# A change to a kernel

A Trainium2 kernel in Tile. Each change is traced through the code before it is run; then its result is given, and at the end why.

## The inputs

From the reference program:

~~~python
D_MODEL = 1024
BATCH = 1
SEQ = 512
DEPTH = 1
SSM_GROUP_CH = 16
SSM_WIDTH = D_MODEL // 2
SSM_GROUPS = SSM_WIDTH // SSM_GROUP_CH
SSM_STATE = 64
DT_MIN = 1e-3
DT_MAX = 1e-1
GMLP_WIDTH = D_MODEL // 2
GMLP_HEADS = 8
GMLP_HEAD_DIM = GMLP_WIDTH // GMLP_HEADS
CHUNK = 128
PROJ_WIDTH = SSM_WIDTH + 2 * GMLP_WIDTH + 2 * D_MODEL
N_EXPERTS = 32
TOP_K = 4
D_EXPERT = D_MODEL
SWIGLU_LIMIT = 7.0
SWIGLU_ALPHA = 1.702
ROUTE_BLOCK = 128
N_MOD = 6
EPS = 1e-6
kernel_name = 'hybrid_s5_gmlp_moe_block'
_first_inputs = setup_inputs
_narrow_inputs = setup_inputs
~~~

The reference program's inputs, by name, type and shape:

~~~text
x: float32 [1, 512, 1024]
c: float32 [1, 1024]
ada_w: float32 [1, 1024, 6144]
ada_b: float32 [1, 6144]
norm1_g: float32 [1, 1024]
w_in: float32 [1, 1024, 3584]
ssm_a_re: float32 [1, 32, 64]
ssm_a_im: float32 [1, 32, 64]
ssm_log_dt: float32 [1, 32]
ssm_b_re: float32 [1, 32, 64, 16]
ssm_b_im: float32 [1, 32, 64, 16]
ssm_c_re: float32 [1, 32, 16, 64]
ssm_c_im: float32 [1, 32, 16, 64]
ssm_d: float32 [1, 512]
ssm_glu_w: float32 [1, 512, 512]
ssm_glu_b: float32 [1, 512]
w_branch_a: float32 [1, 512, 1024]
gmlp_ln_g: float32 [1, 512]
gmlp_ln_b: float32 [1, 512]
gmlp_ws: float32 [1, 8, 128, 128]
gmlp_bs: float32 [1, 8, 128]
w_branch_b: float32 [1, 512, 1024]
w_out: float32 [1, 1024, 1024]
norm2_g: float32 [1, 1024]
router_w: float32 [1, 1024, 32]
router_b: float32 [1, 32]
moe_w_in: float32 [1, 32, 1024, 2048]
moe_b_in: float32 [1, 32, 2048]
moe_w_out: float32 [1, 32, 1024, 1024]
moe_b_out: float32 [1, 32, 1024]
final_g: float32 [1024]
~~~

## The kernel

This version passes the check below. Parts that the changes do not touch are left out, as marked.

~~~python
import math
from contextlib import ExitStack, nullcontext
import concourse.bass as bass
import concourse.tile as tile
from concourse import mybir
from concourse.bass import ds
from concourse._compat import with_exitstack
F32 = mybir.dt.float32
F32R = mybir.dt.float32r
BF16 = mybir.dt.bfloat16
I32 = mybir.dt.int32
U32 = mybir.dt.uint32
AF = mybir.ActivationFunctionType
OP = mybir.AluOpType
MAGIC = 12582912.0
TWO_PI_A = 6.28125
TWO_PI_B = 0.0019350051879882812
TWO_PI_C = 2.0 * math.pi - TWO_PI_A - TWO_PI_B
INV_TWO_PI = 1.0 / (2.0 * math.pi)
LN2_A = 0.693359375
LN2_B = math.log(2.0) - LN2_A
EPS = 1e-6
RSQRT_MAGIC = 1597463007.0
S, D = 512, 1024
NE, TOPK, DE = 32, 4, 1024
SLOT = 32
LAST = 384
NBMAX = S // SLOT
LIMIT, ALPHA = 7.0, 1.702
def dap(src, offset, dims):
    return bass.AP(tensor=src.tensor, offset=src.offset + offset, ap=dims)
@with_exitstack
def tile_hybrid_block(ctx: ExitStack, tc: tile.TileContext, x, c, ada_w, ada_b, norm1_g, w_in,
                      ssm_a_re, ssm_a_im, ssm_log_dt, ssm_b_re, ssm_b_im, ssm_c_re, ssm_c_im,
                      ssm_d, ssm_glu_w, ssm_glu_b, w_branch_a, gmlp_ln_g, gmlp_ln_b, gmlp_ws,
                      gmlp_bs, w_branch_b, w_out, norm2_g, router_w, router_b, moe_w_in,
                      moe_b_in, moe_w_out, moe_b_out, final_g, out, dbg=None, upto=99, nh=20, n_exp=NE, pf=(8, 8, 8, 10, 12)):
    nc = tc.nc
    v, sc, pe, gp = nc.vector, nc.scalar, nc.tensor, nc.gpsimd
    PS = bass.MemoryType.PSUM
    const = ctx.enter_context(tc.tile_pool(name="const", bufs=1))
    big = ctx.enter_context(tc.tile_pool(name="big", bufs=nh))
    dram = ctx.enter_context(tc.tile_pool(name="dram", bufs=1, space=bass.MemoryType.DRAM))
    front = ExitStack()
    sm = front.enter_context(tc.tile_pool(name="sm", bufs=1))
    sst = ExitStack()
    ssm = sst.enter_context(tc.tile_pool(name="ssm", bufs=1, side="right"))
    wst = ExitStack()
    wsp = wst.enter_context(tc.tile_pool(name="wsp", bufs=3))
    psg = front.enter_context(tc.tile_pool(name="psg", bufs=4, space=PS))
    psm = front.enter_context(tc.tile_pool(name="psm", bufs=4, space=PS))
    def H(shape, dt=F32, name="h"):
        return big.tile(shape, dt, tag="H", name=name)
    def G():
        return psg.tile([128, 512], F32, tag="g", name="g")
    def M():
        return psm.tile([128, 512], F32, tag="m", name="m")
    def dump(name, ap):
        if dbg is not None and name in dbg:
            gp.dma_start(dbg[name], ap)
    jp = sm.tile([128, 128], I32, name="jp")
    gp.iota(jp, pattern=[[1, 128]], base=0, channel_multiplier=-1)
    ident = const.tile([128, 128], F32, name="ident")
    v.tensor_scalar(ident, jp, 0.0, None, op0=OP.is_equal)
    halfpi = const.tile([128, 1], F32, name="halfpi")
    v.memset(halfpi, math.pi / 2)
    iota_c = sm.tile([128, 128], F32, name="iota_c")
    gp.iota(iota_c, pattern=[[1, 128]], base=0, channel_multiplier=0,
            allow_small_or_imprecise_dtypes=True)
    ET = mybir.EngineType
    ordered = tc.manual_schedule(engines={ET.PE, ET.DVE, ET.Activation, ET.Pool})
    ordered.__enter__()
    sy = nc.sync
    rt, sml = ssm.tile([128, 128], F32, name="rt"), ssm.tile([128, 34], F32, name="sml")
    rows, cR = sm.tile([64, 128], F32, name="rows"), sm.tile([8, 128], F32, name="cR")
# ... lines 76 to 86 left out
    def quarter_rows(src, offset):
        t = wsp.tile([128, 256], F32, tag="rb", bufs=3, name="rb")
        gp.dma_start(t, dap(src, offset, [[256, 4], [0, 32], [1, 256]]))
        return t
    def ada_load(vec):
        t = []
        for kk in range(4):
            w = H([128, 2, 1024], name="adaw")
            sy.dma_start(w, dap(ada_w, 2 * kk * 128 * 6144 + vec * 1024,
                                [[6144, 128], [128 * 6144, 2], [1, 1024]]))
            t.append(w)
        return t
    def wload(src, width, k0, col):
        w = H([128, 4, 512], name="wraw")
        sy.dma_start(w, dap(src, k0 * 128 * width + col, [[width, 128], [128 * width, 4], [1, 512]]))
        return w
    def wloads(src, width, K, col):
        return [wload(src, width, k0, col) for k0 in range(0, K, 4)]
# ... lines 105 to 130 left out
    def rsqrt_steps(dst, ms, pool, n):
        t = pool.tile([128, n], F32, tag="rs_t", bufs=2, name="rs_t")
        u = pool.tile([128, n], F32, tag="rs_u", bufs=2, name="rs_u")
        yield v.tensor_scalar(t, ms, EPS, None, op0=OP.add)
        yield v.tensor_scalar(dst.bitcast(I32), t.bitcast(I32), -0.5, RSQRT_MAGIC, op0=OP.mult, op1=OP.add)
        for _ in range(3):
            yield v.tensor_mul(u, dst, dst)
            yield v.tensor_mul(u, u, t)
            yield v.tensor_scalar(u, u, -0.5, 1.5, op0=OP.mult, op1=OP.add)
            yield v.tensor_mul(dst, dst, u)
    def rsqrt_of(dst, ms, pool, n):
        for _ in rsqrt_steps(dst, ms, pool, n):
            pass
    def split(dst_hi, dst_lo, src, lo=v):
        sc.activation(dst_hi, src, AF.Copy)
        lo.tensor_sub(dst_lo, src, dst_hi)
    later = []
    class Later:
        def __init__(self, engine):
            self.engine = engine
        def __getattr__(self, op):
            return lambda *a, **k: later.append(lambda: getattr(self.engine, op)(*a, **k))
    lv, ls = Later(v), Later(sc)
    def later_run(n):
        for f in later[:n]:
            f()
        del later[:n]
    def tt(shape, name):
        return ssm.tile([128] + list(shape), F32, name=name)
# ... lines 160 to 165 left out
    cT = sm.tile([128, 8], F32, name="cT")
    sc.activation(cT, cps[:, 0:8], AF.Silu)
    vecs = sm.tile([128, 36], F32, name="vecs")
    b0_c, b1_c, g1_c = vecs[:, 0:8], vecs[:, 8:16], vecs[:, 16:24]
    glu_bc, bs_c = vecs[:, 24:28], vecs[:, 28:36]
    are, aim = cols[:, 0:16], cols[:, 16:32]
# ... lines 172 to 186 left out
    ki = ssm.tile([128, 16], I32, name="ki")
# ... lines 188 to 193 left out
    def reduce_angle(dst, src, kt):
        lv.tensor_scalar(kt, src, INV_TWO_PI, MAGIC, op0=OP.mult, op1=OP.add)
        lv.tensor_scalar(kt, kt, MAGIC, None, op0=OP.subtract)
        lv.scalar_tensor_tensor(dst, kt, -TWO_PI_A, src, op0=OP.mult, op1=OP.add)
        lv.scalar_tensor_tensor(dst, kt, -TWO_PI_B, dst, op0=OP.mult, op1=OP.add)
        lv.scalar_tensor_tensor(dst, kt, -TWO_PI_C, dst, op0=OP.mult, op1=OP.add)
        lv.tensor_scalar(dst, dst, -math.pi, math.pi, op0=OP.max, op1=OP.min)
# ... lines 201 to 217 left out
    LB = tt([2, 4, 16], "LB")
    LC = tt([2, 4, 16], "LC")
# ... lines 220 to 223 left out
    def cmul(dr, di, ar, ai, br, bi, p, q):
        lv.tensor_mul(p, ar, br)
        lv.tensor_mul(q, ai, bi)
        lv.tensor_sub(dr, p, q)
        lv.tensor_mul(p, ar, bi)
        lv.tensor_mul(q, ai, br)
        lv.tensor_add(di, p, q)
# ... lines 231 to 253 left out
    CB = tt([2, 4, 16], "CB")
# ... lines 255 to 268 left out
    ssq8, ssq = sm.tile([128, 2, 4], F32, name="ssq8"), sm.tile([128, 4], F32, name="ssq")
# ... lines 270 to 274 left out
    cTr = sm.tile([128, 8, 32], F32, name="cTr")
# ... lines 276 to 278 left out
    rstd1 = sm.tile([128, 4], F32, name="rstd1")
# ... lines 280 to 288 left out
    def ada_vec(vec, w):
        ps = M()
        for k in range(8):
            for q in range(4):
                pe.matmul(ps[32 * q:32 * q + 32, 0:256], cTr[:, k, :],
                          w[k // 2][:, k % 2, 256 * q:256 * q + 256], start=(k == 0), stop=(k == 7))
        return ps
    def to_cols(row, name):
        ps = M()
        for j in range(2):
            pe.transpose(ps[:, 128 * j:128 * j + 128], row[:, 128 * j:128 * j + 128], ident)
        col = sm.tile([128, 8], F32, name=name)
        v.tensor_copy(col.rearrange("p (q j) -> p q j", j=2),
                      ps[:, 0:256].rearrange("p (j q r) -> p q j r", j=2, q=4)[:, :, :, 0])
        return col
    splits, split_done = [], [0]
    def product(acts, channel_major, evac, raws, lo=gp):
        P = dict(acts=acts, cm=channel_major, evac=evac, ws={}, base=len(splits), n=len(acts) // 2)
        for kp in range(P["n"]):
            splits.append((P, kp, raws[kp // 2][:, 2 * (kp % 2):2 * (kp % 2) + 2, :], lo))
        return P
    def split_to(n):
        for P, kp, raw, lo in splits[split_done[0]:n]:
            whi = wsp.tile([128, 2, 512], F32R, tag="whi", name="whi")
            wlo = wsp.tile([128, 2, 512], F32R, tag="wlo", name="wlo")
            split(whi, wlo, raw, lo)
            P["ws"][kp] = (whi, wlo)
        split_done[0] = max(split_done[0], min(n, len(splits)))
# ... lines 317 to 330 left out
    def step(P, kp, ahead=2, bank=G):
        if kp == 0:
            P["ps"] = [bank() for _ in range(4)]
        split_to(P["base"] + kp + 1 + ahead)
        for m in range(4):
            block(P, kp, m)
    def steps(P, ahead=2, bank=G):
        for kp in range(P["n"]):
            step(P, kp, ahead, bank)
    def expand(dre, dim, coef, xre, xim, tmp, k0, neg):
        def cc(i):
            return coef[:, i, :, k0:k0 + 4].rearrange("p t k -> p k t").unsqueeze(3).to_broadcast([128, 4, 4, 16])
        def xx(a_):
            return a_[:, k0:k0 + 4].unsqueeze(2).to_broadcast([128, 4, 4, 16])
# ... lines 345 to 352 left out
        else:
            v.tensor_add(im, im, p)
        for d, s_ in ((dre, re), (dim, im)):
            for g in range(2):
                dv = d.rearrange("p k (t g h) -> p k t g h", t=4, g=2)
                sc.activation(dv[64 * g:64 * g + 64, :, :, g, :], s_[64 * g:64 * g + 64], AF.Copy)
    def operators_b(qd):
        expand(Be[qd][0], Be[qd][1], CB, bre, bim, ex[qd][:, 1], 4 * qd, False)
    def transposed_b(qd):
        for a_ in range(2):
            ps = M()
            for j in range(4):
                pe.transpose(ps[:, 128 * j:128 * j + 128], Be[qd][a_][:, j], ident)
            sc.activation(BT[a_][:, 4 * qd:4 * qd + 4].rearrange("p a b -> p (a b)"), ps, AF.Copy)
    def t2(shape=(128, 512), name="t2"):
        return wsp.tile(list(shape), F32, tag="t2", bufs=2, name=name)
# ... lines 369 to 371 left out
    us = dram.tile([512, 4, 128], F32, name="us")
    zs = dram.tile([128, 16, 128], F32, name="zs")
    uT = []
    def evac_u(m, ps):
        if m == 0:
            uT.append(H([128, 4, 4, 128], name="uT"))
        sc.activation(uT[0][:, m], ps.rearrange("p (c t) -> p t c", t=4), AF.Copy)
        if m % 2:
            nc.scalar.dma_start(us[128 * m - 128:128 * m + 128].rearrange("(m p) t c -> p m t c", p=128),
                                uT[0][:, m - 1:m + 1])
# ... lines 382 to 385 left out
    a1, sh1 = sm.tile([128, 8], F32, name="a1"), sm.tile([128, 8], F32, name="sh1")
# ... lines 387 to 406 left out
    def h_in(k):
        hps[k] = ps = M()
        for i in range(4):
            pe.transpose(ps[:, 128 * i:128 * i + 128], xt[i // 2][:, i % 2, 128 * k:128 * k + 128], ident)
    def h_low():
        if low[0]:
            v.tensor_sub(*low[0])
        low[0] = None
    def h_out(k):
        h32 = t2(name="h32")
        v.tensor_scalar(h32, hps[k], a1[:, k:k + 1], sh1[:, k:k + 1], op0=OP.mult, op1=OP.add)
        sc.activation(hT[k][0], h32, AF.Copy)
        h_low()
        low[0] = (hT[k][1], h32, hT[k][0])
# ... lines 421 to 452 left out
    BT = [H([128, 16, 128], name="BT") for _ in range(2)]
# ... lines 454 to 489 left out
    CC = [H([128, 16, 128], name="CC") for _ in range(2)]
    IM = H([128, 16, 4, 32], name="IM")
# ... lines 492 to 524 left out
    U = H([128, 16, 128], name="U")
    for t in range(4):
        sy.dma_start(U[32 * t:32 * t + 32], dap(us, 128 * t, [[512, 32], [32 * 512, 16], [1, 128]]))
    pidx = ssm.tile([128, 4], F32, name="pidx")
    pi = sm.tile([128, 2], I32, name="pi")
# ... lines 530 to 554 left out
    def scan_in(qd):
# ... lines 556 to 575 left out
        ss = wsp.tile([128, 2, 4, 129], F32, tag="ss", bufs=1, name="ss")
# ... lines 577 to 588 left out
    def scan_out(qd):
        k0, ss = 4 * qd, state[qd]
        ps = M()
        for j in range(4):
            o = ps[:, 128 * j:128 * j + 128]
            pe.matmul(o, IM[:, k0 + j].rearrange("p a b -> p (a b)"), U[:, k0 + j], start=True, stop=False)
            pe.matmul(o, CC[0][:, k0 + j], ss[:, 0, j, 0:128], start=False, stop=False)
            pe.matmul(o, CC[1][:, k0 + j], ss[:, 1, j, 0:128], start=False, stop=True)
        zq = U[:, k0:k0 + 4]
        sc.activation(zq.rearrange("p a b -> p (a b)"), ps, AF.Gelu_apprx_tanh)
        nc.scalar.dma_start(zs[:, k0:k0 + 4], zq)
    sig = {}
    def gate(g, half, raws, lo=gp):
        sig[g, half] = t = H([128, 4, 512], name="sig")
        return product(hT, True, lambda m, ps, t=t: sc.activation(t[:, m], ps, AF.Sigmoid), raws, lo)
# ... lines 604 to 625 left out
    rows4 = dram.tile([4, 1024], F32, name="rows4")
    def ada_row(vec, r, w, col=None):
        rb_ = quarter_rows(ada_b, 1024 * vec)
        ps = ada_vec(vec, w)
        rv = t2(name="rv")[:, 0:256]
        if vec == 4:
            g2_ = quarter_rows(norm2_g, 0)
            v.scalar_tensor_tensor(rv, ps[:, 0:256], 1.0, rb_, op0=OP.add, op1=OP.add)
            v.tensor_mul(rv, rv, g2_)
        else:
            v.tensor_add(rv, ps[:, 0:256], rb_)
        gp.dma_start(dap(rows4, 1024 * r, [[256, 4], [1, 256]]), rv[0:128:32, :])
        return to_cols(rv, col) if col else None
# ... lines 639 to 646 left out
    bst, mv = sm.tile([128, 4, 6], F32, name="bst"), sm.tile([128, 4, 2], F32, name="mv")
# ... lines 648 to 651 left out
    rstdv = sm.tile([128, 4], F32, name="rstdv")
# ... lines 653 to 692 left out
    def branch_b(half):
        t = sig[1, half]
        return product(umT, True, lambda m, ps: v.tensor_mul(t[:, m], ps, t[:, m]), raw_b[half])
# ... lines 696 to 707 left out
    def evac_glu(m, ps):
        t = t2(name="gs")
        sc.activation(t, ps, AF.Sigmoid, bias=glu_bc[:, m:m + 1])
        v.tensor_mul(zt[:, m], t, zt[:, m])
        sc.activation(ahi[:, m], zt[:, m], AF.Copy)
        if low[0]:
            v.tensor_sub(*low[0])
        low[0] = (alo[:, m], zt[:, m], ahi[:, m])
        if m == 3:
            v.tensor_sub(*low[0])
            low[0] = None
# ... lines 719 to 746 left out
    mc = ctx.enter_context(tc.tile_pool(name="mc", bufs=1, side="right", reuse_waits="tile"))
# ... lines 748 to 758 left out
    qsel = mc.tile([128, 3, 128], F32, bufs=1, name="qsel")
    esel = mc.tile([128, 16], F32, bufs=1, name="esel")
# ... lines 761 to 768 left out
    v.tensor_copy(sf, si)
    v.tensor_scalar(qsel[:, 0], sf[:, 0], sf[:, 3, 0:1], None, op0=OP.is_equal)
    v.tensor_scalar(qsel[:, 1], sf[:, 1], sf[:, 3, 0:1], None, op0=OP.is_equal)
    v.tensor_scalar(sf[:, 1], sf[:, 1], 1.0, None, op0=OP.add)
    v.tensor_scalar(qsel[:, 2], sf[:, 1], sf[:, 3, 0:1], None, op0=OP.is_equal)
    v.tensor_scalar(esel, sf[:, 2, 0:16], sf[:, 3, 1:2], None, op0=OP.is_equal)
    steps(pglu)
    steps(pb[1], 2, M)
    acc = dram.tile([S + 64, 1024], F32, name="acc")
    hrow = dram.tile([S, 1024], F32, name="hrow")
# ... lines 779 to 806 left out
    def scale_columns(half):
        for t in raw_o[half]:
            gp.tensor_mul(t, t, g1[:, 512 * half:512 * half + 512].unsqueeze(1).to_broadcast([128, 4, 512]))
# ... lines 810 to 822 left out
    W = {}
    def weight_loads():
        for e in range(n_exp):
            W[e] = ([], [])
            for k in range(8):
# ... lines 828 to 838 left out
    def prefetch(upto_):
        while loaded[0] < upto_ and next(loads, 1) is None:
            loaded[0] += 1
    gate2q = mc.tile([128, 256], F32, bufs=1, name="gate2q")
    gate2h = mc.tile([128, 512], F32, bufs=1, name="gate2h")
# ... lines 844 to 852 left out
    tri = sm.tile([128, 128], BF16, name="tri")
    v.tensor_scalar(tri, jp, 0.0, None, op0=OP.is_gt)
    ones = sm.tile([128, 128], BF16, name="ones")
    v.memset(ones, 1.0)
    pidf = sm.tile([128, 3], F32, name="pidf")
    pii = sm.tile([128, 2], I32, name="pii")
# ... lines 859 to 863 left out
    offs = mc.tile([128, 4], F32, name="offs")
    v.tensor_scalar(offs[:, 0:1], pq, -4.0, None, op0=OP.add)
    v.tensor_sub(offs[:, 1:2], ptok, pq)
    v.tensor_scalar(offs[:, 1:2], offs[:, 1:2], float(4 * S + 4), None, op0=OP.add)
    v.tensor_scalar(offs[:, 2:3], pj2, -2.0, None, op0=OP.add)
    v.tensor_sub(offs[:, 3:4], ptok, pj2)
    v.tensor_scalar(offs[:, 3:4], offs[:, 3:4], float(2 * S + 2), None, op0=OP.add)
    rep64 = sm.tile([128, 128], F32, name="rep64")
    gp.iota(iota_r, pattern=[[0, 2], [1, 64]], base=0, channel_multiplier=0,
            allow_small_or_imprecise_dtypes=True)
    v.tensor_scalar(rep64, iota_r, ptok, None, op0=OP.is_equal)
    gp.iota(iota_r, pattern=[[0, 4], [1, 32]], base=0, channel_multiplier=0,
            allow_small_or_imprecise_dtypes=True)
    for j in range(4):
        v.tensor_scalar(rep32[j], iota_r, 32.0 * j, ptok, op0=OP.add, op1=OP.is_equal)
    one_col = sm.tile([128, 1], F32, name="one_col")
    v.memset(one_col, 1.0)
    tok4 = sm.tile([128, 4], F32, name="tok4")
    for i in range(4):
        v.tensor_scalar(tok4[:, i:i + 1], ptok, float(128 * i + 1), None, op0=OP.add)
    hx = wsp.tile([128, 2, 4, 129], F32, tag="ss", bufs=1, name="hx").rearrange("p a b c -> p (a b c)")
    ssq2, rstd2 = sm.tile([128, 2, 4], F32, name="ssq2"), sm.tile([128, 4], F32, name="rstd2")
    lg = sm.tile([128, 4, 32], F32, name="lg")
    lps = {}
    m8, i8 = sm.tile([128, 4, 8], F32, name="m8"), sm.tile([128, 4, 8], U32, name="i8")
    wts, wsum, negm = [sm.tile([128, 4, n], F32, name=m) for n, m in ((4, "wts"), (1, "wsum"), (1, "negm"))]
    mk = hx[:, 512:768].bitcast(BF16).rearrange("p (i k e) -> p i k e", i=4, k=4)
    pos = mc.tile([128, 16], F32, name="pos")
    i32 = iota_c[:, 0:32].unsqueeze(1).to_broadcast([128, 4, 32])
    sc.activation(wsum[:, 0], iota_c[:, 0:1], AF.Exp)
    iota_l = iota_r
    gp.tensor_copy(iota_l, iota_c)
    def transposes(i, j):
        xx = x2[i // 2][:, i % 2, 512 * j:512 * j + 512]
        ps = M()
        for k in range(4):
            pe.transpose(ps[:, 128 * k:128 * k + 128], xx[:, 128 * k:128 * k + 128], ident)
        xT = wsp.tile([128, 512], F32, tag="t2", bufs=2, name="xT")
        sc.activation(xT, ps, AF.Copy)
        return xT
    def logits(i, j, xT):
        ps = M()
        if j:
            pe.matmul(ps[:, 0:32], ident, lg[:, i], start=True, stop=False)
        for k in range(4):
            pe.matmul(ps[:, 0:32], xT[:, 128 * k:128 * k + 128], rw[:, 4 * j + k], start=(j == k == 0), stop=(k == 3))
        if j:
            lps[i] = ps[:, 0:32]
        else:
            sc.activation(lg[:, i], ps[:, 0:32], AF.Copy)
    def after_out(half, m, ps):
        xx = x2[m // 2][:, m % 2]
        hs = slice(512 * half, 512 * half + 512)
        v.tensor_add(xx[:, hs], ps, xx[:, hs])
        sc.activation(hx[:, 0:512], xx[:, hs], AF.Square, scale=1.0 / 32.0, accum_out=ssq2[:, half, m:m + 1])
        if half:
            nc.sync.dma_start(acc[128 * m:128 * m + 128], xx)
            prefetch(pf[m + 1])
    def norm(i):
        y = rstd2[:, i:i + 1]
        t, u = [sm.tile([128, 1], F32, tag=n, bufs=2, name=n) for n in ("rs1", "rs2")]
        yield v.tensor_scalar(t, ssq2[:, 0, i:i + 1], ssq2[:, 1, i:i + 1], EPS, op0=OP.add, op1=OP.add)
        yield v.tensor_scalar(y.bitcast(I32), t.bitcast(I32), -0.5, RSQRT_MAGIC, op0=OP.mult, op1=OP.add)
        yield v.tensor_scalar(t, t, -0.5, None, op0=OP.mult)
        for _ in range(3):
            yield v.tensor_scalar(u, y, y, t, op0=OP.mult, op1=OP.mult)
            yield v.scalar_tensor_tensor(y, u, 1.5, y, op0=OP.add, op1=OP.mult)
    def choose(i):
        y, ns = rstd2[:, i:i + 1], slice(4 * i, 4 * i + 4)
        yield v.scalar_tensor_tensor(lg[:, i], lps[i], y, lbias, op0=OP.mult, op1=OP.add)
        yield v.max(m8[:, i], lg[:, i])
        yield v.max_index(i8[:, i], m8[:, i], lg[:, i])
        yield v.tensor_tensor(mk[:, i], i8[:, i, 0:4].unsqueeze(2).to_broadcast([128, 4, 32]), i32, op=OP.is_equal)
        sc.activation(negm[:, i], m8[:, i, 0:1], AF.Copy, scale=-1.0)
        sc.activation(wts[:, i], m8[:, i, 0:4], AF.Exp, bias=negm[:, i], accum_out=wsum[:, i])
        sc.activation(rv[:, ns, 0], mk[:, i], AF.Copy, scale=tok4[:, i:i + 1])
    def scaled(i):
        xx, y, h2 = x2[i // 2][:, i % 2], rstd2[:, i:i + 1], h2s[i // 2][:, i % 2]
        js = slice(0, 1024 if i < 3 else LAST)
        sc.activation(h2[:, js], xx[:, js], AF.Copy, scale=y)
        gp.tensor_mul(h2[:, js], h2[:, js], g2row[:, js])
        gp.tensor_add(h2[:, js], h2[:, js], sh2row[:, js])
        if i < 3:
            gp.dma_start(hrow[128 * i:128 * i + 128], h2)
    def last_rows():
        xx, y, h2, js = x2[1][:, 1], rstd2[:, 3:4], h2s[1][:, 1], slice(LAST, 1024)
        yield v.scalar_tensor_tensor(h2[:, js], xx[:, js], y, g2row[:, js], op0=OP.mult, op1=OP.mult)
        yield v.tensor_add(h2[:, js], h2[:, js], sh2row[:, js])
        nc.sync.dma_start(hrow[384:512], h2)
    def placed(i):
        pps = M()
        for j in range(i, -1, -1):
            for k in range(4):
                pe.matmul(pps[:, 0:32], tri if j == i else ones, mk[:, j, k], start=(j == i and k == 0),
                          stop=(j == 0 and k == 3))
        return pps
    def positions(i, pps):
        ns = slice(4 * i, 4 * i + 4)
        yield v.tensor_mul(rv[:, ns, 1], mk[:, i], pps[:, 0:32].unsqueeze(1).to_broadcast([128, 4, 32]))
        yield v.reduce_sum(pos[:, ns], rv[:, ns, 1], axis=mybir.AxisListType.X)
        yield v.tensor_tensor(oh[:, ns, 0:64], iota_l[:, 0:64].unsqueeze(1).to_broadcast([128, 4, 64]),
                              pos[:, ns].unsqueeze(2).to_broadcast([128, 4, 64]), op=OP.is_equal)
        yield v.reciprocal(wsum[:, i], wsum[:, i])
        yield v.tensor_scalar(wts[:, i], wts[:, i], wsum[:, i], None, op0=OP.mult)
        yield v.tensor_mul(rv[:, ns, 1], mk[:, i], wts[:, i].unsqueeze(2).to_broadcast([128, 4, 32]))
    def one_hots(first, n, i):
        for k in range(4 * i, 4 * i + 4):
            v.tensor_scalar(oh[:, k, 0:n], iota_l[:, 0:n], float(first), pos[:, k:k + 1], op0=OP.add, op1=OP.is_equal)
    def spread(t, n, i):
        for k in range(4 * i, 4 * i + 4):
            pe.matmul(t[0:n, 0:64], oh[:, k, 0:n], rv[:, k].rearrange("p a e -> p (a e)"),
                      start=(k == 0), stop=(k == 15))
    def in_turn(*gens):
        gens = list(gens)
        while gens:
            gens = [g for g in gens if next(g, in_turn) is not in_turn]
    step(po[0], 2)
    step(po[0], 3)
    h2s = [H([128, 2, 1024], name="h2") for _ in range(2)]
    prefetch(pf[0])
    xT = {}
    po[1]["ps"] = [G() for _ in range(4)]
    for kp, m in [(0, m) for m in range(4)] + [(kp, m) for m in range(4) for kp in range(1, 4)]:
        split_to(len(splits) - 3 + (m if kp == 0 else 3))
        block(po[1], kp, m)
        if kp == 0:
            xT[m, 0] = transposes(m, 0)
            if m:
                logits(m - 1, 0, xT[m - 1, 0])
        elif kp == 1:
            if m == 0:
                logits(3, 0, xT[3, 0])
            else:
                xT[m - 1, 1] = transposes(m - 1, 1)
                scaled(m - 1)
        elif kp == 2 and m:
            logits(m - 1, 1, xT[m - 1, 1])
        elif kp == 3 and m < 3:
            in_turn(*([choose(m - 1)] if m else []), norm(m), *([positions(m - 2, placed(m - 2))] if m > 1 else []))
    xT[3, 1] = transposes(3, 1)
    slot_ps = psg.tile([128, 512], F32, tag="g", name="slot_ps")
    spread(slot_ps, 64, 0)
    pps = placed(1)
    in_turn(choose(2), norm(3))
    scaled(3)
    logits(3, 1, xT[3, 1])
    in_turn(choose(3), positions(1, pps))
    in_turn(positions(2, placed(2)), last_rows())
    spread(slot_ps, 64, 1)
    pps = placed(3)
    spread(slot_ps, 64, 2)
    in_turn(positions(3, pps))
    spread(slot_ps, 64, 3)
    wst.close()
    rt = ctx.enter_context(tc.tile_pool(name="rt", bufs=1, side="right", reuse_waits="tile"))
    tab0 = rt.tile([128, 1, 32, 3], I32, name="tab0")
    tab1 = rt.tile([128, 4, 32, 3], I32, name="tab1")
    tabl = dram.tile([18, 128, 96], I32, name="tabl")
    nbt = rt.tile([1, 33], I32, name="nbt")
    nbf = sm.tile([1, 33], F32, name="nbf")
    cps = M()
    for j in range(4):
        for k in range(4):
            pe.matmul(cps[:, 0:32], ones, mk[:, j, k], start=(j == k == 0), stop=(j == k == 3))
    v.tensor_scalar(nbf[:, 0:32], cps[0:1, 0:32], 1.0 / SLOT, (SLOT - 1) / (2.0 * SLOT), op0=OP.mult, op1=OP.add)
    v.tensor_scalar(nbf[:, 0:32], nbf[:, 0:32], MAGIC, MAGIC, op0=OP.add, op1=OP.subtract)
    v.reduce_max(nbf[:, 32:33], nbf[:, 0:32], axis=mybir.AxisListType.X)
    v.tensor_copy(nbt, nbf)
    def tables(t, n, reps, tab, mul, o, ps_, tile_):
        N = len(reps)
        r = tile_("slt")[0:n]
        sc.activation(r, t[0:n, 0:64], AF.Copy)
        ps = ps_()
        for b, rep in enumerate(reps):
            pe.matmul(ps[:, 64 * b:64 * b + 64], rep[0:n], r, start=True, stop=True)
        pv = ps[:, 0:64 * N].rearrange("p (n v e) -> p n v e", n=N, v=2)
        iv, em = [tile_(n).rearrange("p (n e) -> p n e", e=32)[:, 0:N] for n in ("iv", "em")]
        v.tensor_scalar(em, pv[:, :, 0], 0.0, None, op0=OP.is_equal)
        v.tensor_scalar(iv, pv[:, :, 0], mul, offs[:, o:o + 1], op0=OP.mult, op1=OP.add)
        v.scalar_tensor_tensor(tab[:, :, :, 0], em, 8192.0, iv, op0=OP.mult, op1=OP.add)
        v.scalar_tensor_tensor(tab[:, :, :, 1], em, offs[:, o + 1:o + 2], iv, op0=OP.mult, op1=OP.add)
        sc.activation(tab[:, :, :, 2].bitcast(F32), pv[:, :, 1], AF.Copy)
    def front_tile(n):
        return sm.tile([128, 64], F32, name=n)
    tables(slot_ps, 64, [rep64], tab0, 2.0, 2, M, front_tile)
    ordered.__exit__(None, None, None)
    xab = [rt.tile([128, 512], F32, name=f"xab{a}") for a in range(3)]
    xcd = [[rt.tile([128, 256], F32, name=f"xcd{a}{b}") for b in range(3)] for a in range(3)]
    for t in xab + xcd[0] + xcd[1] + xcd[2]:
        gp.memset(t, 0.0)
    if upto < 3:
        front.close()
        return
    front.close()
    mo = ctx.enter_context(tc.tile_pool(name="mo", bufs=2, reuse_waits="tile"))
    pab = ctx.enter_context(tc.tile_pool(name="pab", bufs=1, space=PS, reuse_waits="tile"))
    pcd = ctx.enter_context(tc.tile_pool(name="pcd", bufs=3, space=PS, reuse_waits="tile"))
    pst = ctx.enter_context(tc.tile_pool(name="pst", bufs=2, space=PS, reuse_waits="tile"))
    def mo_tile(n):
        if n == "slt":
            return mo.tile([128, 512], F32, tag="xab", bufs=2, name=n)[:, 0:64]
        return mo.tile([128, 256], F32, tag={"iv": "g", "em": "u"}[n], bufs=1, name=n)[:, 0:128]
    def PT():
        return pst.tile([128, 512], F32, tag="pt", name="pt")
    def gather(dst, rows_, idx, n):
        gp.indirect_dma_start(out=dst, out_offset=None, in_=rows_,
                              in_offset=bass.IndirectOffsetOnAxis(ap=idx, axis=0),
                              bounds_check=n * S - 1, oob_is_err=False)
    nbs = {}
    def gather_all(e, b=0, end=3):
        if b == 0:
            nbs[e] = nc.values_load(nbt[0:1, e:e + 1], min_val=0, max_val=NBMAX)
            gather(xab[e % 3], hrow2, tab0[:, 0, e, 0:1], 2)
        else:
            gather(xcd[e % 3][b - 1], hrow4, rows_of(e)[b - 1][:, 0:1], 4)
        if b < end:
            with tc.If(nbs[e] > b + 2):
                gather_all(e, b + 1, end)
    def rows_of(e):
        return [tab1[:, b, e] for b in range(3)]
    def transposed(src, n, tag, bufs):
        ps = PT()
        for j in range(n):
            pe.transpose(ps[:, 128 * j:128 * j + 128], src[:, 128 * j:128 * j + 128], ident)
        t = mo.tile([128, 128 * n], F32, tag=tag, bufs=bufs, name=tag)
        sc.activation(t, ps[:, 0:128 * n], AF.Copy)
        return t.rearrange("p (a b) -> p a b", a=n)
    def swiglu(p, act_tag, act_bufs):
        g, u, sg = [mo.tile([128, 256], F32, tag=t, bufs=1, name=t) for t in ("g", "u", "s")]
        act = mo.tile([128, 256], F32, tag=act_tag, bufs=act_bufs, name="act")
        v.tensor_scalar(g, p[:, 0:256], LIMIT, None, op0=OP.min)
        sc.activation(sg, g, AF.Sigmoid, scale=ALPHA)
        v.tensor_scalar(u, p[:, 256:512], -LIMIT, LIMIT, op0=OP.max, op1=OP.min)
        v.tensor_mul(g, g, sg)
        v.scalar_tensor_tensor(act, u, 1.0, g, op0=OP.add, op1=OP.mult)
        return act
    def biased(o, s_, n, cols_, first=True):
        return pe.matmul(o, s_, bhl[:, n, cols_], start=first, stop=False)
    def ab_up(xT, wi, sel, n):
        p = [pab.tile([128, 512], F32, tag=f"pu{u}", name="pu") for u in range(2)]
        for u in range(2):
            biased(p[u], sel[:, 1 + u], n, slice(0, 512))
        for k, u in [(k, u) for k in range(4) for u in range(2)] + [(k, u) for u in range(2) for k in range(4, 8)]:
            for g in range(2):
                pe.matmul(p[u][64 * g:64 * g + 64, :].rearrange("p (a b) -> p a b", a=2),
                          xT[:, k % 4, 64 * (k // 4):64 * (k // 4) + 64],
                          wi[k][:, :, 512 * g + 256 * u:512 * g + 256 * u + 256], start=False, stop=(k == 7))
        return p
    def ab_down(p, aT, j, wo, ks):
        for k in ks:
            for g in range(2):
                pe.matmul(p[64 * g:64 * g + 64, :], aT[:, k % 2, 16 * (k - k % 4):16 * (k - k % 4) + 64],
                          wo[k // 2 + j][:, k % 2, 512 * g:512 * g + 512], start=False, stop=(j == 1 and k == 5))
    def PC():
        return pcd.tile([128, 512], F32, tag="pc", name="pc")
    def c_up(xT, wi, sel, n, out=("actc", 3)):
        p = PC()
        biased(p, sel[:, 0], n, slice(0, 512))
        for k in range(8):
            for g in range(4):
                pe.matmul(p[32 * g:32 * g + 32, :].rearrange("p (a b) -> p a b", a=2),
                          xT[:, k % 2, 32 * (k // 2):32 * (k // 2) + 32], wi[k][:, :, 256 * g:256 * g + 256],
                          start=False, stop=(k == 7))
        return swiglu(p, *out)
    def c_down(aT, wo, sel, n, row):
        p = PC()
        biased(p[:, 0:256], sel[:, 0], n, slice(512, 768))
        for k in range(8):
            for g in range(4):
                pe.matmul(p[32 * g:32 * g + 32, 0:256], aT[:, k % 2, 32 * (k // 2):32 * (k // 2) + 32],
                          wo[k // 2][:, k % 2, 256 * g:256 * g + 256], start=False, stop=(k == 7))
        y = mo.tile([128, 256], F32, tag="yc", bufs=2, name="yc")
        v.scalar_tensor_tensor(y, p[:, 0:256], row[:, 2:3].bitcast(F32), gate2q, op0=OP.mult, op1=OP.mult)
        give(y, acc4, row[:, 1:2])
    def give(y, rows_, icol):
        gp.indirect_dma_start(out=rows_, out_offset=bass.IndirectOffsetOnAxis(ap=icol, axis=0),
                              in_=y, in_offset=None, compute_op=OP.add)
    def late_cols(e, ib):
        t = mo.tile([128, 3], I32, tag="lc", bufs=1, name="lc")
        gp.dma_start(t, tabl[ds(ib, 1), :, 3 * e:3 * e + 3].rearrange("o p w -> (o p) w"))
        return t
    late = dram.tile([NBMAX, 128, 256], F32, name="late")
    def of(ib):
        return late[ds(ib, 1)].rearrange("o p d -> (o p) d")
    gather_all(0, end=0)
    def later_tables(ch):
        t = PT()
        for i in range(4):
            one_hots(128 * ch - 64, 128, i)
            spread(t, 128, i)
        tab = mo.tile([128, 512], F32, tag="yab", bufs=1, name="tl")[:, 0:384].bitcast(I32) if ch > 1 else None
        tab = tab.rearrange("p (n e w) -> p n e w", n=4, w=3) if ch > 1 else tab1
        tables(t, 128, rep32, tab, 4.0, 0, PT, mo_tile)
        gp.dma_start(tabl[4 * ch - 2:4 * ch + 2].rearrange("n p f -> p n f"), tab.rearrange("p n e w -> p n (e w)"))
    later_tables(1)
    with tc.If(nc.values_load(nbt[0:1, 32:33], min_val=0, max_val=NBMAX) > 6):
        for ch in (2, 3, 4):
            later_tables(ch)
    with tc.If(nbs[0] > 2):
        gather_all(0, 1, 2)
    with tc.If(nbs[0] > 4):
        gather_all(0, 3)
    gather_all(1)
    first = dram.tile([1, 96], I32, name="first")
    nc.sync.dma_start(first, tab0[0:1].rearrange("p a e w -> p (a e w)"))
    prefetch(24)
    def expert(e, xT, sel):
        (wi, wo), n, nb = W[e], e // 16, nbs[e]
        x_, rows_ = xcd[e % 3], rows_of(e)
        if e + 2 < n_exp:
            gather_all(e + 2)
        act = [None] * 3
        def x_of(b):
            return transposed(x_[b], 2, "xc", 2)
        def up(b):
            act[b] = c_up(x_of(b), wi, sel, n)
        def down(b):
            c_down(transposed(act[b], 2, "ac", 2), wo, sel, n, rows_[b])
        def up_late():
            with tc.For_i(5, nb, 1) as ib:
                gather(x_[2], hrow4, late_cols(e, ib)[:, 0:1], 4)
                gp.dma_start(of(ib), c_up(x_of(2), wi, sel, n, ("yc", 2)))
        def down_late():
            with tc.For_i(5, nb, 1) as ib:
                al = mo.tile([128, 256], F32, tag="yc", bufs=2, name="al")
                gp.dma_start(al, of(ib))
                c_down(transposed(al, 2, "ac", 2), wo, sel, n, late_cols(e, ib))
        def more(f, late_f, b=0):
            with tc.If(nb > b + 2):
                if b < 3:
                    f(b)
                    more(f, late_f, b + 1)
                else:
                    late_f()
        more(up, up_late)
        p = ab_up(xT, wi, sel, n)
        ab = [swiglu(t, "act", 2) for t in p]
        nxt = start(e + 1) if e + 1 < n_exp else None
        aT0 = transposed(ab[0], 2, "aab", 2)
        more(down, down_late)
        pd = pab.tile([128, 512], F32, tag="pd", name="pd")
        for u in range(2):
            biased(pd[:, 256 * u:256 * u + 256], sel[:, 1 + u], n, slice(512, 768), u == 0)
        ab_down(pd, aT0, 0, wo, (0, 1))
        aT1 = transposed(ab[1], 2, "aab", 2)
        ab_down(pd, aT0, 0, wo, (4, 5))
        ab_down(pd, aT1, 1, wo, (0, 1, 4, 5))
        yo = mo.tile([128, 512], F32, tag="yab", bufs=1, name="yab")
        v.scalar_tensor_tensor(yo, pd, tab0[:, 0, e, 2:3].bitcast(F32), gate2h, op0=OP.mult, op1=OP.mult)
        give(yo, acc2, tab0[:, 0, e, 1:2])
        if e + 2 < n_exp:
            prefetch(12 * (e + 3))
        return nxt
    def start(e):
        xT = transposed(xab[e % 3], 4, "xab", 2)
        sel = mo.tile([128, 3, 128], F32R, tag="sel", bufs=2, name="sel")
        v.tensor_scalar(sel, qsel, esel[:, e % 16:e % 16 + 1], None, op0=OP.mult)
        return xT, sel
    with tc.manual_schedule(engines={mybir.EngineType.PE}):
        s_ = start(0)
        for e in range(n_exp):
            s_ = expert(e, *s_)
    fg = H([128, 1024], name="fg")
    nc.sync.dma_start(fg, dap(final_g, 0, [[0, 128], [1, 1024]]))
    fs, fr = mo.tile([128, 4], F32, bufs=1, name="fs"), mo.tile([128, 4], F32, bufs=1, name="fr")
    for i in range(4):
        t = H([128, 2, 1024], name="fin")
        nc.sync.dma_start(t[:, 0], acc[128 * i:128 * i + 128])
        sc.activation(t[:, 1], t[:, 0], AF.Square, scale=1.0 / 32.0, accum_out=fs[:, i:i + 1])
        rsqrt_of(fr[:, i:i + 1], fs[:, i:i + 1], mo, 1)
        v.scalar_tensor_tensor(t[:, 1], t[:, 0], fr[:, i:i + 1], fg, op0=OP.mult, op1=OP.mult)
        nc.sync.dma_start(dap(out, i * 128 * 1024, [[1024, 128], [1, 1024]]), t[:, 1])
_INS = ['x', 'c', 'ada_w', 'ada_b', 'norm1_g', 'w_in', 'ssm_a_re', 'ssm_a_im', 'ssm_log_dt',
        'ssm_b_re', 'ssm_b_im', 'ssm_c_re', 'ssm_c_im', 'ssm_d', 'ssm_glu_w', 'ssm_glu_b',
        'w_branch_a', 'gmlp_ln_g', 'gmlp_ln_b', 'gmlp_ws', 'gmlp_bs', 'w_branch_b', 'w_out',
        'norm2_g', 'router_w', 'router_b', 'moe_w_in', 'moe_b_in', 'moe_w_out', 'moe_b_out',
        'final_g']
def kernel(**inputs):
    import numpy as np
    import concourse.bacc as bacc
    from concourse.bass_utils import run_bass_kernel_spmd
    nc = bacc.Bacc("TRN2", target_bir_lowering=False, num_devices=1)
    arrays, args = {}, []
    for name in _INS:
        a = np.ascontiguousarray(inputs[name])
        arrays[f"in_{name}"] = a
        args.append(nc.dram_tensor(f"in_{name}", a.shape, mybir.dt.from_np(a.dtype),
                                   kind="ExternalInput").ap())
    args.append(nc.dram_tensor("out", (1, S, D), F32, kind="ExternalOutput").ap())
    with tile.TileContext(nc) as tc:
        tile_hybrid_block(tc, *args)
    r = run_bass_kernel_spmd(nc, [arrays], core_ids=[0])
    return r.results[0]["out"]
~~~

## The check

Each version is built for the chip and then run in the instruction-level simulator with its race detector on. The run must end, and the outputs must be finite and agree with the reference within bounds. A version can fail by a data race, a semaphore race, a deadlock, NaN or inf, wrong values, a read of memory that it has not written, or a refusal by the build. The simulator fills memory that was never written with NaN and refuses most reads of bytes that still belong to an earlier tile. Tile gives a tile its slot at its first write; tiles of one tag take their slots in the order in which the code first writes them, while other ready work may be reordered; a deadlock over slots is found when the kernel is built. The race detector takes semaphore waits and drains, with what follows from them, as order. Queue order serves between TensorE's matmuls and transposes, except in the row-tile case below; on another engine it does not order a compute instruction's write after an earlier compute instruction's read, whatever the distance. It also counts as data races, when nothing orders them, two engines on one PSUM bank and 32-partition quadrant, reads included; two matmuls from different row tiles of one tiling mode into one bank and quadrant; and two Pool instructions in which different Q7 cores both read or both write the same 16 partitions, the cores being counted from each operand's start partition. A wait on an engine's compute instruction covers its earlier compute instructions. Most reads of SBUF or PSUM bytes last written under another tensor's name are refused, padding included.

## Change 1, to the kernel above

~~~diff
--- before.py
+++ after.py
@@ -1146,6 +1146,11 @@
     def of(ib):
         return late[ds(ib, 1)].rearrange("o p d -> (o p) d")
     gather_all(0, end=0)
+    def start(e):
+        xT = transposed(xab[e % 3], 4, "xab", 2)
+        sel = mo.tile([128, 3, 128], F32R, tag="sel", bufs=2, name="sel")
+        v.tensor_scalar(sel, qsel, esel[:, e % 16:e % 16 + 1], None, op0=OP.mult)
+        return xT, sel
     def later_tables(ch):
         t = PT()
         for i in range(4):
@@ -1156,6 +1161,9 @@
         tables(t, 128, rep32, tab, 4.0, 0, PT, mo_tile)
         gp.dma_start(tabl[4 * ch - 2:4 * ch + 2].rearrange("n p f -> p n f"), tab.rearrange("p n e w -> p n (e w)"))
     later_tables(1)
+    ordered = tc.manual_schedule(engines={ET.PE})
+    ordered.__enter__()
+    s_ = start(0)
     with tc.If(nc.values_load(nbt[0:1, 32:33], min_val=0, max_val=NBMAX) > 6):
         for ch in (2, 3, 4):
             later_tables(ch)
@@ -1214,15 +1222,9 @@
         if e + 2 < n_exp:
             prefetch(12 * (e + 3))
         return nxt
-    def start(e):
-        xT = transposed(xab[e % 3], 4, "xab", 2)
-        sel = mo.tile([128, 3, 128], F32R, tag="sel", bufs=2, name="sel")
-        v.tensor_scalar(sel, qsel, esel[:, e % 16:e % 16 + 1], None, op0=OP.mult)
-        return xT, sel
-    with tc.manual_schedule(engines={mybir.EngineType.PE}):
-        s_ = start(0)
-        for e in range(n_exp):
-            s_ = expert(e, *s_)
+    for e in range(n_exp):
+        s_ = expert(e, *s_)
+    ordered.__exit__(None, None, None)
     fg = H([128, 1024], name="fg")
     nc.sync.dma_start(fg, dap(final_g, 0, [[0, 128], [1, 1024]]))
     fs, fr = mo.tile([128, 4], F32, bufs=1, name="fs"), mo.tile([128, 4], F32, bufs=1, name="fr")
~~~

### Trace

1. Hunks in order.
 - Hunk 1 defines `start(e)` earlier, after `gather_all(0, end=0)`. It touches tag `"xab"` (2 slots of [128,512] F32), tag `"sel"` (2 slots), PSUM tag `"pt"` (2 banks), `xab[e % 3]`, `qsel` and `esel`.
 - Hunk 2 opens `tc.manual_schedule(engines={ET.PE})` after `later_tables(1)` and calls `s_ = start(0)` before the `> 6` block.
 - Hunk 3 drops the old `start` and the `with`; the expert loop runs inside the same schedule, which `ordered.__exit__` ends before `fg`.

2. Names. `start` uses `transposed`, `xab`, `mo`, `qsel`, `esel`, `ident`: all bound above the new definition. `expert` calls `start(e + 1)` as a closure, and it is bound by then. `ET` comes from the top of the function. The first `ordered` has been exited just after `tables(slot_ps, ...)`, so rebinding the name loses nothing.

3. Is `xab[0]` written before the moved read? `gp.memset(t, 0.0)` fills all 512 columns, then `gather(xab[e % 3], hrow2, tab0[:, 0, e, 0:1], 2)` with e=0 runs outside any `If`, since `gather_all(0, end=0)` has b=0 and stops. Both precede `start(0)` in code, so the transposes carry a dependency on the gather. The gathers passed over, `gather_all(0, 1, 2)`, `gather_all(0, 3)` and `gather_all(1)`, write `xcd[0]` and `xab[1]`, never `xab[0]`. The next writer of `xab[0]` is `gather_all(3)` in `expert(1)`, tracked against the earlier reads.

4. `sel`: `qsel` is written by the three `is_equal` lines plus `esel` long before, in `mc`, which stays open. Its two slots hold experts 0 and 1 as previously; no table code uses tag `"sel"`. The F32R output on VectorE and the SBUF operands are unchanged.

5. Tag `"xab"` is shared: `mo_tile("slt")` also takes it. Code order of first writes is now slt(ch1), xT(0), then inside the block slt(ch2), slt(ch3), slt(ch4), then xT(1). Formerly xT(0) followed the block. xT(0) lives until `ab_up` in `expert(0)`, beyond the block. Can three slt tiles go through one remaining slot?
 - slt(ch1): slot A, dead after its four matmuls `rep[0:n], r`.
 - xT(0): slot B, held.
 - slt(ch2): slot A, once ch1's matmuls are done.
 - slt(ch3): A again after ch2's four matmuls; slt(ch4) the same.
 - xT(1): A after ch4's matmuls, or after ch1's if the block is not taken.
 Strict rotation would give slt(ch3) slot B and a cycle, because B is freed only behind the block. Slots, however, are taken from a pool of free ones, not by turn, so A serves. Every slt's only reader is PE in its own `tables`, so each release happens inside the block.

6. Stale bytes: slt writes columns 0:64 and reads just `t[0:n, 0:64]`; xT writes all 512 with `sc.activation(t, ps[:, 0:128 * n], AF.Copy)`, n=4. No read reaches another tile's data.

7. PSUM `"pt"`: ch1 takes two banks (t, ps), `start(0)` one, then each ch two. ch1's t is freed after `sc.activation(r, t[0:n, 0:64])`, so start's transposes can take it. Start's bank is freed by its copy to xT, which waits on nothing in the block. Within ch2, t and ps need both banks; the second becomes free once ch1's last `pv` reader and start's copy have finished. All those precede the block. Banks differ or are handed over by tracked waits, so no two engines share one unordered; the PSUM page of the Trainium skill asks for a guard per bank and quadrant, and the releases give it.

8. PE order now pinned: four transposes, then per ch: `spread` for i=0..3, then four `rep` matmuls, then the experts. Does any wait on later PE work? `spread(t,128,i)` needs `oh` from VectorE; `one_hots` for the next i or ch waits only for earlier spreads to have read `oh`. The `rep` matmuls need `r`, copied from t after k=15. Each edge points backwards, first, middle and last ch alike. Tags `g`, `u` and `yab` are untouched by `start`.

9. Loads: `prefetch(24)` and the DMAs lie under a schedule naming PE alone; they hold no PE instruction. The tail after `__exit__` has none either. The left-out `weight_loads` is not altered.

10. Weighing. The riskiest new access is xT(0) holding one of two `"xab"` slots across the conditional block; `pe.matmul(ps[:, 64 * b:64 * b + 64], rep[0:n], r, ...)` as the last read of each slt closes it, given free-slot allocation. A slot deadlock at build is the only residual risk. The forecast is a pass.

Verdict before the run: it passes the check (chance of passing: 82 in 100).

### Result

The version deadlocked.

~~~text
DeadlockException: Deadlock detected!
Tile sel_4536 (needed by I-4537, InstTensorScalarPtr from kernel.py::1152) is waiting for a slot of tag 'sel' (without tag= or offset=, a tile's tag is its name) of pool 'mo' (bufs=2); all of that tag's slots are held by sel_3441, sel_3976.
Tile slt_3492 (needed by I-3457, BassTileConditionalBlock from kernel.py::1167) is waiting for a slot of tag 'xab' of pool 'mo' (bufs=2); only 1 of that tag's slots is held (by xab_3439), but this control-flow block can't start until as many are free as its body uses.
Tile wi_3658 (needed by I-3659, InstDMACopy from kernel.py::829) is waiting for a slot of tag 'H' of pool 'big' (bufs=20); all of that tag's slots are held by bhl_2275, oh_2751, rx_2440, wi_2862, wi_2864, wi_2866, wi_2868, wi_2870, wi_2872, wi_2874, wi_2876, wi_3648, wi_3650, wi_3652, wi_3654, wi_3656, wo_3092, wo_3094, wo_3163, wo_3165.
If the tiles on a line above must be live at the same time, raise bufs= for their tag or give some of them another tag.
  line 1255, in kernel: with tile.TileContext(nc) as tc:
~~~

## Trying a fix

The message says that the conditional block of line 1167 cannot start: `slt_3492` wants tag `xab` of pool `mo` (bufs=2), one slot is held by `xab_3439`, and the block needs as many free as its body uses. That held tile is the `xT` of the moved `s_ = start(0)`, which sets the fault off: `xT` lives until `ab_up` in `expert(0)`, behind the block. The body writes three `slt` tiles and evidently counts both slots, so reuse of one slot inside it does not help. The `sel` and `H` lines concern later experts and weight loads queued behind it. A repair must keep `slt` off the tag that `xT` holds. Tag `s` is idle until the first `swiglu`. A third 2 KiB `xab` slot would serve too, but costs SBUF.

~~~diff
--- before.py
+++ after.py
@@ -1062,5 +1062,5 @@
     def mo_tile(n):
         if n == "slt":
-            return mo.tile([128, 512], F32, tag="xab", bufs=2, name=n)[:, 0:64]
+            return mo.tile([128, 256], F32, tag="s", bufs=1, name=n)[:, 0:64]
         return mo.tile([128, 256], F32, tag={"iv": "g", "em": "u"}[n], bufs=1, name=n)[:, 0:128]
     def PT():
~~~

The block then needs the one slot of `s`, free once the chapter-1 `rep` matmuls have read their `slt`; `xT` keeps its `xab` slot undisturbed. Each later `slt` waits only for earlier matmuls, and `sg` follows the block. The slot shape [128, 256] already exists, so no space is added. The remaining risk is a second demand of the block, such as both `pt` banks, but the bank of `start(0)` is released by its copy. A pass is likely. Chance of passing: 88 in 100.

The patched version passed the check.

The run confirms that taking `slt` off tag `xab` removes the deadlock, with no second fault behind it; the patched version was not run on a chip. It does not show the exact demand of the block beyond the message, by which one free `xab` slot is too few. Nor does it show that a third `xab` slot would fit, or that it would serve, as the try said: beside the held `xT` it leaves two free, and the body writes three `slt` tiles. The try's "must" is also too strong, since moving `xT` to a tag of its own would separate the two as well. The patch cures the fault and keeps the whole change. Within the block the single slot adds no new wait on PE work: each `slt` copy already waits for its own `spread`, which the PE order puts behind the previous table's `rep` matmuls. Tag `act` is another candidate.

## Why change 1 failed

The deciding rule comes from the message: a control-flow block is admitted as a unit, and the slots that the first writes in its body take have to be free at entry. The PE schedule keeps the block ahead of the `ab_up` that would free the held tile, which closes the cycle. In the passing kernel `start(0)` stood after the block, so the tag's earlier user was the `slt` of ch 1, whose readers come before it.

On a chip. The build stops while the instructions are being ordered, so no program exists and nothing reaches a chip.

The trace in hindsight. Step 5 found the right tag, the right holder and the right three tiles, then closed the suspicion with "Slots, however, are taken from a pool of free ones, not by turn, so A serves." It treated slots as claimed one at a time while the body runs, so that "each release happens inside the block" could help.

The printed code offered the count: `for ch in (2, 3, 4)` with one `slt` each, `bufs=2`, and xT(0) alive until `expert(0)`. The admission rule itself is in the message.

Step 8's "Each edge points backwards" leaves out the block's own edge: as a whole it waits for a release behind it. Step 10 named a slot deadlock as the residual risk but repeated the closing of step 5. Step 7's `"pt"` argument survives, since the bank of `start(0)` is released by the copy to xT, and the patched version passed with it unchanged. Step 3's list of writes is incomplete, since `gather_all(1)` also writes `xcd[1]` inside its `If` blocks, but its point about `xab[0]` holds.

To carry over. When a tile's first write is moved ahead of a control-flow block that does not use it, such as a `tc.If`, and its last reader is kept behind it, as by the PE schedule here, check its tag: if the body writes as many tiles of that tag as its `bufs`, or more, the block cannot start, because releases inside the body do not help it to start.
